# PEER value product rebuilt with tokens on the partitions in three PSUM banks, with a close time and dealing rates per layer

A Trainium2 kernel in Tile, reviewed for correctness before it was run.

## The reference

~~~python
import math
import jax, jax.numpy as jnp
from jax import lax
import numpy as np
D_MODEL = 1024
BATCH = 1
SEQ = 256
DEPTH = 2
N_MEM = 256
N_MIXERS = 2
D_MIX = D_MODEL
ML_HEADS = 4
ML_HEAD_DIM = 192
ML_WIDTH = ML_HEADS * ML_HEAD_DIM
ML_CHUNK = 64
RG_WIDTH = 768
RG_BLOCKS = 8
RG_BLOCK_DIM = RG_WIDTH // RG_BLOCKS
RG_CONV = 4
RG_C = 8.0
XA_HEADS = 4
XA_HEAD_DIM = 64
XA_WIDTH = XA_HEADS * XA_HEAD_DIM
PEER_HEADS = 8
PEER_KEYS = 128
PEER_EXPERTS = PEER_KEYS * PEER_KEYS
PEER_HALF = 128
PEER_QDIM = 2 * PEER_HALF
PEER_TOPK = 16
PEER_TOK_BLOCK = 128
DN_ALPHA = (2 * DEPTH) ** 0.25
DN_BETA = (8 * DEPTH) ** -0.25
LN_EPS = 1e-5
N_A = (DEPTH + 1) // 2
N_B = DEPTH // 2
ML_IN = 4 * ML_WIDTH + 2 * ML_HEADS + XA_WIDTH
RG_IN = 2 * RG_WIDTH + XA_WIDTH
kernel_name = "hybrid_mlstm_rglru_peer_deepnorm"
def layer_norm(x, g, b):
    xf = x.astype(jnp.float32)
    mu = jnp.mean(xf, axis=-1, keepdims=True)
    var = jnp.mean(jnp.square(xf - mu), axis=-1, keepdims=True)
    y = (xf - mu) * lax.rsqrt(var + LN_EPS) * g.astype(jnp.float32) + b.astype(jnp.float32)
    return y.astype(x.dtype)
def cross_attention(xq, mem, w_kv):
    B, S, _ = xq.shape
    M = mem.shape[1]
    q = xq.reshape(B, S, XA_HEADS, XA_HEAD_DIM).astype(jnp.float32)
    kv = (mem @ w_kv).astype(jnp.float32)
    k = kv[..., :XA_WIDTH].reshape(B, M, XA_HEADS, XA_HEAD_DIM)
    v = kv[..., XA_WIDTH:].reshape(B, M, XA_HEADS, XA_HEAD_DIM)
    s = jnp.einsum('bshd,bmhd->bhsm', q, k) * (XA_HEAD_DIM ** -0.5)
    p = jax.nn.softmax(s, axis=-1)
    o = jnp.einsum('bhsm,bmhd->bshd', p, v)
    return o.reshape(B, S, XA_WIDTH).astype(xq.dtype)
def mlstm_mixer(zm, b_gates, norm_g):
    B, S, _ = zm.shape
    H, dh, L = ML_HEADS, ML_HEAD_DIM, ML_CHUNK
    nc = S // L
    W = ML_WIDTH
    q, k, v, o, g = jnp.split(zm, [W, 2 * W, 3 * W, 4 * W], axis=-1)
    g = g.astype(jnp.float32) + b_gates.astype(jnp.float32)
    ig = g[..., :H]
    lf = jax.nn.log_sigmoid(g[..., H:])
    def to_chunks(t):
        return t.astype(jnp.float32).reshape(B, nc, L, H, dh).transpose(1, 0, 3, 2, 4)
    def gate_chunks(t):
        return t.reshape(B, nc, L, H).transpose(1, 0, 3, 2)
    qc = to_chunks(q)
    kc = to_chunks(k) * (dh ** -0.5)
    vc = to_chunks(v)
    causal = jnp.tril(jnp.ones((L, L), dtype=bool))
    def step(carry, inp):
        C, n, m = carry
        qq, kk, vv, ii, ff = inp
        b = jnp.cumsum(ff, axis=-1)
        dmat = b[..., :, None] - b[..., None, :] + ii[..., None, :]
        dmat = jnp.where(causal, dmat, -jnp.inf)
        inter = b + m[..., None]
        mj = jnp.maximum(jnp.max(dmat, axis=-1), inter)
        w = jnp.exp(dmat - mj[..., None])
        s = jnp.einsum('bhld,bhsd->bhls', qq, kk) * w
        sc = jnp.exp(inter - mj)
        num = sc[..., None] * jnp.einsum('bhld,bhde->bhle', qq, C) + jnp.einsum('bhls,bhse->bhle', s, vv)
        den = sc * jnp.einsum('bhld,bhd->bhl', qq, n) + jnp.sum(s, axis=-1)
        h = num / jnp.maximum(jnp.abs(den), jnp.exp(-mj))[..., None]
        bl = b[..., -1]
        gl = bl[..., None] - b + ii
        m_new = jnp.maximum(bl + m, jnp.max(gl, axis=-1))
        wg = jnp.exp(gl - m_new[..., None])
        decay = jnp.exp(bl + m - m_new)
        C_new = decay[..., None, None] * C + jnp.einsum('bhl,bhld,bhle->bhde', wg, kk, vv)
        n_new = decay[..., None] * n + jnp.einsum('bhl,bhld->bhd', wg, kk)
        return (C_new, n_new, m_new), h
    init = (jnp.zeros((B, H, dh, dh), jnp.float32), jnp.zeros((B, H, dh), jnp.float32),
            jnp.zeros((B, H), jnp.float32))
    _, hc = lax.scan(step, init, (qc, kc, vc, gate_chunks(ig), gate_chunks(lf)))
    h = hc.transpose(1, 0, 3, 2, 4).reshape(B, S, H, dh)
    mu = jnp.mean(h, axis=-1, keepdims=True)
    var = jnp.mean(jnp.square(h - mu), axis=-1, keepdims=True)
    hn = (h - mu) * lax.rsqrt(var + LN_EPS) * norm_g.astype(jnp.float32).reshape(H, dh)
    y = hn.reshape(B, S, W) * jax.nn.sigmoid(o.astype(jnp.float32))
    return y.astype(zm.dtype)
def rglru_mixer(zr, conv_w, conv_b, w_a, b_a, w_x, b_x, lam):
    B, S, _ = zr.shape
    gate = zr[..., :RG_WIDTH]
    xr = zr[..., RG_WIDTH:]
    xr = lax.conv_general_dilated(xr, conv_w[:, None, :], window_strides=(1,),
                                  padding=[(RG_CONV - 1, 0)],
                                  dimension_numbers=('NWC', 'WIO', 'NWC'),
                                  feature_group_count=RG_WIDTH) + conv_b
    xb = xr.reshape(B, S, RG_BLOCKS, RG_BLOCK_DIM)
    r = jax.nn.sigmoid((jnp.einsum('bsgi,gij->bsgj', xb, w_a).reshape(B, S, RG_WIDTH) + b_a).astype(jnp.float32))
    i = jax.nn.sigmoid((jnp.einsum('bsgi,gij->bsgj', xb, w_x).reshape(B, S, RG_WIDTH) + b_x).astype(jnp.float32))
    log_a = -RG_C * r * jax.nn.softplus(-lam.astype(jnp.float32))
    a = jnp.exp(log_a)
    u = jnp.sqrt(-jnp.expm1(2.0 * log_a)) * (i * xr.astype(jnp.float32))
    def combine(e1, e2):
        a1, b1 = e1
        a2, b2 = e2
        return a1 * a2, a2 * b1 + b2
    _, h = lax.associative_scan(combine, (a, u), axis=1)
    y = h * jax.nn.gelu(gate.astype(jnp.float32), approximate=False)
    return y.astype(zr.dtype)
def peer_ffn(x, w_q, subkeys, u_tab, v_tab):
    B, S, D = x.shape
    n = PEER_TOK_BLOCK
    xt = x.reshape((B * S) // n, n, D)
    sk = subkeys.astype(jnp.float32)
    def block(xb):
        q = (xb @ w_q).reshape(n, PEER_HEADS, 2, PEER_HALF).astype(jnp.float32)
        s = jnp.einsum('nhpc,pkc->nhpk', q, sk)
        sv, si = lax.top_k(s, PEER_TOPK)
        cand = sv[:, :, 0, :, None] + sv[:, :, 1, None, :]
        cand_id = si[:, :, 0, :, None] * PEER_KEYS + si[:, :, 1, None, :]
        fv, fi = lax.top_k(cand.reshape(n, PEER_HEADS, PEER_TOPK * PEER_TOPK), PEER_TOPK)
        eid = jnp.take_along_axis(cand_id.reshape(n, PEER_HEADS, PEER_TOPK * PEER_TOPK), fi, axis=-1)
        gw = jax.nn.softmax(fv, axis=-1)
        u = u_tab[eid]
        act = jax.nn.gelu(jnp.einsum('nhkd,nd->nhk', u, xb).astype(jnp.float32), approximate=False)
        coef = (gw * act).astype(x.dtype)
        return jnp.einsum('nhk,nhkd->nd', coef, v_tab[eid])
    y = lax.map(block, xt)
    return y.reshape(B, S, D)
def setup_inputs(seed: int = 0) -> dict:
    key = jax.random.key(seed)
    ks = jax.random.split(key, 24)
    D = D_MODEL
    nrm = jax.random.normal
    x = nrm(ks[0], (BATCH, SEQ, D), jnp.float32)
    mem = nrm(ks[1], (BATCH, N_MEM, D), jnp.float32)
    mlstm_w_in = nrm(ks[2], (N_A, D, ML_IN), jnp.float32) * D ** -0.5
    f_bias = jnp.linspace(3.0, 6.0, ML_HEADS, dtype=jnp.float32)
    mlstm_b_gates = jnp.concatenate([
        0.1 * nrm(ks[3], (N_A, ML_HEADS), jnp.float32),
        f_bias[None, :] + 0.1 * nrm(ks[4], (N_A, ML_HEADS), jnp.float32)], axis=-1)
    mlstm_norm_g = 1.0 + 0.02 * nrm(ks[5], (N_A, ML_WIDTH), jnp.float32)
    rglru_w_in = nrm(ks[6], (N_B, D, RG_IN), jnp.float32) * D ** -0.5
    rglru_conv_w = nrm(ks[7], (N_B, RG_CONV, RG_WIDTH), jnp.float32) * RG_CONV ** -0.5
    rglru_conv_b = 0.01 * nrm(ks[8], (N_B, RG_WIDTH), jnp.float32)
    rglru_w_a = nrm(ks[9], (N_B, RG_BLOCKS, RG_BLOCK_DIM, RG_BLOCK_DIM), jnp.float32) * RG_BLOCK_DIM ** -0.5
    rglru_b_a = 0.01 * nrm(ks[10], (N_B, RG_WIDTH), jnp.float32)
    rglru_w_x = nrm(ks[11], (N_B, RG_BLOCKS, RG_BLOCK_DIM, RG_BLOCK_DIM), jnp.float32) * RG_BLOCK_DIM ** -0.5
    rglru_b_x = 0.01 * nrm(ks[12], (N_B, RG_WIDTH), jnp.float32)
    a0 = jax.random.uniform(ks[13], (N_B, RG_WIDTH), jnp.float32, 0.9, 0.999)
    p = a0 ** (1.0 / RG_C)
    rglru_lam = jnp.log(p) - jnp.log1p(-p)
    xattn_w_kv = nrm(ks[14], (DEPTH, D, 2 * XA_WIDTH), jnp.float32) * D ** -0.5
    w_out = nrm(ks[15], (DEPTH, D_MIX, D), jnp.float32) * (D_MIX ** -0.5) * DN_BETA
    ln1_g = 1.0 + 0.02 * nrm(ks[16], (DEPTH, D), jnp.float32)
    ln1_b = 0.01 * nrm(ks[17], (DEPTH, D), jnp.float32)
    peer_w_q = nrm(ks[18], (DEPTH, D, PEER_HEADS * PEER_QDIM), jnp.float32) * D ** -0.5
    peer_subkeys = nrm(ks[19], (DEPTH, 2, PEER_KEYS, PEER_HALF), jnp.float32) * PEER_HALF ** -0.5
    peer_u = nrm(ks[20], (DEPTH, PEER_EXPERTS, D), jnp.float32) * D ** -0.5
    peer_v = nrm(ks[21], (DEPTH, PEER_EXPERTS, D), jnp.float32) * (D ** -0.5) * DN_BETA
    ln2_g = 1.0 + 0.02 * nrm(ks[22], (DEPTH, D), jnp.float32)
    ln2_b = 0.01 * nrm(ks[23], (DEPTH, D), jnp.float32)
    return {"x": x, "mem": mem,
            "mlstm_w_in": mlstm_w_in, "mlstm_b_gates": mlstm_b_gates, "mlstm_norm_g": mlstm_norm_g,
            "rglru_w_in": rglru_w_in, "rglru_conv_w": rglru_conv_w, "rglru_conv_b": rglru_conv_b,
            "rglru_w_a": rglru_w_a, "rglru_b_a": rglru_b_a, "rglru_w_x": rglru_w_x, "rglru_b_x": rglru_b_x,
            "rglru_lam": rglru_lam, "xattn_w_kv": xattn_w_kv, "w_out": w_out,
            "ln1_g": ln1_g, "ln1_b": ln1_b, "peer_w_q": peer_w_q, "peer_subkeys": peer_subkeys,
            "peer_u": peer_u, "peer_v": peer_v, "ln2_g": ln2_g, "ln2_b": ln2_b}
def reference(x, mem, mlstm_w_in, mlstm_b_gates, mlstm_norm_g, rglru_w_in, rglru_conv_w, rglru_conv_b,
              rglru_w_a, rglru_b_a, rglru_w_x, rglru_b_x, rglru_lam, xattn_w_kv, w_out,
              ln1_g, ln1_b, peer_w_q, peer_subkeys, peer_u, peer_v, ln2_g, ln2_b):
    for i in range(DEPTH):
        j = i // N_MIXERS
        if i % N_MIXERS == 0:
            z = x @ mlstm_w_in[j]
            hm = mlstm_mixer(z[..., :ML_IN - XA_WIDTH], mlstm_b_gates[j], mlstm_norm_g[j])
            xq = z[..., ML_IN - XA_WIDTH:]
        else:
            z = x @ rglru_w_in[j]
            hm = rglru_mixer(z[..., :RG_IN - XA_WIDTH], rglru_conv_w[j], rglru_conv_b[j],
                             rglru_w_a[j], rglru_b_a[j], rglru_w_x[j], rglru_b_x[j], rglru_lam[j])
            xq = z[..., RG_IN - XA_WIDTH:]
        ha = cross_attention(xq, mem, xattn_w_kv[i])
        mix = jnp.concatenate([hm, ha], axis=-1) @ w_out[i]
        x = layer_norm(DN_ALPHA * x + mix, ln1_g[i], ln1_b[i])
        y = peer_ffn(x, peer_w_q[i], peer_subkeys[i], peer_u[i], peer_v[i])
        x = layer_norm(DN_ALPHA * x + y, ln2_g[i], ln2_b[i])
    return x
_drawn_inputs = setup_inputs
def setup_inputs(seed=0):
    import zlib
    import numpy as np
    out = dict(_drawn_inputs(seed))
    spreads = {}
    factors = {'mlstm_norm_g': 8.0,
     'rglru_conv_b': 7.709,
     'rglru_b_a': 26.189,
     'rglru_b_x': 8.0,
     'ln1_b': 3.485,
     'peer_w_q': 7.494,
     'peer_subkeys': 7.453,
     'peer_u': 8.0,
     'peer_v': 7.474,
     'ln2_b': 3.601}
    for name, (base, spread) in spreads.items():
        noise = np.random.default_rng([zlib.crc32(name.encode()), seed]).standard_normal(out[name].shape)
        drawn = base * np.exp(spread * noise) if base else spread * noise
        out[name] = __import__('jax').numpy.asarray(drawn.astype(out[name].dtype))
    for name, factor in factors.items():
        out[name] = (out[name] * factor).astype(out[name].dtype)
    return out
~~~

## The kernel before

This version passed the check below.

Parts that the change does not touch are left out, as marked.

~~~python
import math
from contextlib import ExitStack
import concourse.bass as bass
import concourse.tile as tile
from concourse import mybir
F32 = mybir.dt.float32
F32R = mybir.dt.float32r
F16 = mybir.dt.float16
I32 = mybir.dt.int32
U32 = mybir.dt.uint32
AF = mybir.ActivationFunctionType
ALU = mybir.AluOpType
AX = mybir.AxisListType
PSUM = bass.MemoryType.PSUM
DRAM = bass.MemoryType.DRAM
P = 128
D = 1024
T = 256
DT = 8
ALPHA = 4.0 ** 0.25
EPS = 1e-5
GSCALE = 32768.0
N0 = 64
NEG = -1.0e30
SENT = -3.0e38
RAW_BUFS, HL_BUFS = 5, 3
POOL_COLS = 512
HALF_COLS = 384
STEP_US = 2.65
LATE = 4
EXTRA = 3
MIX_COLS = 0
GAP, GAP_R = 56, 8
FILL = (10, 5, 15)
EXTRAS = (EXTRA, 5)
NS = 64
N = T - NS
STEPS = N // 4
GROUPS = P // NS
CLOSE, ADD = 104, 110
RATES = (0.65, 0.85, 0.6, 0.52)
DOT = 1.28
SPLIT = 1.25
ROWS_BUFS = 4
PLAIN = "plain"
def plain(i):
    return i < 16 or i < 50 and i % 2 or N0 <= i < N0 + STEPS or i == P - 1
MEM1 = (109, 111, 113, 115, 117, 119, 121)
KV = (lambda n: 512 * n, lambda n: 512 * n + 256)
ORDER = (6, 7, 0, 1, 2, 3, 4, 5)
CAND = [(0, 1, 16, 0), (1, 1, 8, 16), (2, 1, 5, 24), (3, 1, 4, 29), (4, 1, 3, 33), (5, 3, 2, 36), (8, 8, 1, 42)]
NCAND = 50
ROWS = [(16, 16), (24, 8), (29, 5), (33, 4), (36, 3), (38, 2), (40, 2), (42, 2)]
TAIL0 = 42
LO, HI, ALL = slice(0, 64), slice(64, 128), slice(0, 128)
KMAP = [[(0, 0, ALL)], [(0, 1, LO), (1, 1, HI)], [(1, 0, ALL)], [(2, 0, ALL)], [(2, 1, LO), (3, 1, HI)], [(3, 0, ALL)]]
class Trunk:
    def __init__(self, ctx, tc, A, out):
        self.ctx, self.tc, self.nc, self.A, self.out = ctx, tc, tc.nc, A, out
        pool = lambda name, bufs=1, **k: ctx.enter_context(tc.tile_pool(name=name, bufs=bufs, **k))
        self.const = pool("const")
        self.raw = pool("raw", RAW_BUFS)
        self.hl = pool("hl", HL_BUFS)
        self.small = pool("small", 2)
        self.half_v = pool("half_v", space=DRAM).tile([P, 512], F32, name="half_v")
        self.ps = pool("ps", 8, space=PSUM)
        self.items = []
        self.st = None
        self.flip = False
        self.sides = []
        self.n_load = self.n_split = self.n_got = self.n_flight = 0
        self.kept = {}
        self.loaded, self.split = {}, {}
    def bank(self):
        return self.ps.tile([P, 512], F32, name="bank")
    def copy(self, dst, src, scale=1.0):
        self.flip = not self.flip
        if self.flip:
            self.nc.scalar.activation(dst, src, AF.Copy, scale=scale)
        elif scale == 1.0:
            self.nc.vector.tensor_copy(dst, src)
        else:
            self.nc.vector.tensor_scalar(dst, src, scale, None, op0=ALU.mult)
    def add(self, ap, n, dest=None, keep=None, cuts=1):
        self.items.append((ap, n, dest, keep, [slice(i * n // cuts, (i + 1) * n // cuts) for i in range(cuts)]))
    def pump(self, upto):
        nc = self.nc
        upto = min(upto, len(self.items))
        while self.n_split < upto:
# ... lines 90 to 94 left out
            if keep is not None:
                self.kept[keep] = r
                continue
            if dest is PLAIN:
                self.split[i] = (r, None)
                continue
            if type(dest) is int:
                h, l = self.extra[dest]
            elif dest is None:
                h = self.hl.tile([P, D], F32R, name="wH")[:, :n]
                l = self.hl.tile([P, D], F32R, name="wL")[:, :n]
            else:
                h, l = dest()
            for c in cuts:
                (nc.vector.tensor_copy if self.cast_dve else nc.scalar.copy)(h[:, c], r[:, c])
            k = n if getattr(dest, "pool", False) else min(n, self.pool_cols)
            if len(cuts) > 1:
                for c in cuts:
                    e = (nc.vector, nc.gpsimd)[c.start > 0]
                    e.tensor_sub(l[:, c], r[:, c], h[:, c].bitcast(F32))
                k = n
            elif k and self.chained:
                nc.vector.tensor_sub(l[:, k:], r[:, k:], h[:, k:].bitcast(F32))
                k += 2
                nc.gpsimd.tensor_sub(l[:, :k], r[:, :k], h[:, :k].bitcast(F32))
                k = n
            elif k:
                nc.gpsimd.tensor_sub(l[:, :k], r[:, :k], h[:, :k].bitcast(F32))
            if k < n:
                rest = lambda l=l, r=r, h=h, c=slice(k, n): nc.vector.tensor_sub(l[:, c], r[:, c], h[:, c].bitcast(F32))
                self.put_off(rest) if self.put_off else rest()
            self.split[i] = (h, l)
            self.n_flight -= getattr(dest, "stage", None) is None
            self.load(len(self.items))
    def load(self, upto):
        while self.n_load < upto:
# ... lines 131 to 134 left out
            r = stage() if stage else self.raw.tile([P, D], F32, name="raw")[:, :n]
# ... lines 136 to 143 left out
    def release(self, *names):
        for n in names:
            del self.kept[n]
            self.n_flight -= 1
        self.load(len(self.items))
    def next(self, ahead=HL_BUFS):
# ... lines 150 to 158 left out
        self.tick()
        return self.split.pop(i)
    def beside(self, gen):
        self.sides.append(gen)
    def tick(self):
        for g in list(self.sides):
            if next(g, self) is self:
                self.sides.remove(g)
# ... lines 167 to 170 left out
    put_off = ahead = spare = None
    chained = False
    cast_dve = False
    def mm3(self, out, sH, sL, mH, mL, start, stop):
        mm = self.nc.tensor.matmul
        mm(out, sH, mH, start=start, stop=False, skip_group_check=True)
        mm(out, sH, mL, start=False, stop=False, skip_group_check=True)
        mm(out, sL, mH, start=False, stop=stop, skip_group_check=True)
    def proj_t(self, ntile, mov):
        mH, mL = mov
        banks = [self.bank() for _ in range((ntile + 1) // 2)]
        for dt in range(DT):
            h, l = self.next()
            for j in range(ntile):
                c = slice(j * P, (j + 1) * P)
                self.mm3(banks[j // 2][:, (j % 2) * T:(j % 2 + 1) * T], h[:, c], l[:, c],
                         mH[:, dt, :], mL[:, dt, :], dt == 0 and j % 2 == 0, dt == DT - 1)
        return banks
    def proj_n(self, splits, stat, order=range(DT), tail=0, extra=EXTRA, hook=(-1, None)):
        sH, sL = stat
        parts = [splits, (512, 256, 256) if tail else splits]
        banks = [[self.bank() for _ in p] for p in parts]
        late = []
        def products(tt, k, late):
            t = slice(tt * P, (tt + 1) * P)
            w = parts[tt][k]
            c0 = sum(parts[tt][:k])
            for n_, dt_, (h, l) in late:
                self.mm3(banks[tt][k][:, :w], sH[:, dt_, t], sL[:, dt_, t], h[:, c0:c0 + w], l[:, c0:c0 + w],
                         n_ == 0, n_ == last[tt])
        n_ring = DT - 2 - extra
        last = (DT - 1, DT - 1 - n_ring if tail else DT - 1)
        for n, dt in enumerate(order):
            if n == hook[0]:
                hook[1]()
            late.append((n, dt, self.next(min(HL_BUFS + min(n, extra), DT - n) if tail else HL_BUFS)))
            if n + 1 > DT - tail and n + 1 < DT:
                continue
            if tail and n + 1 == DT:
                break
            for tt in range(2):
                for k in range(len(parts[tt])):
                    products(tt, k, late)
            late = []
        if not tail:
            return banks
        ln = self.norm(banks, False, True)
        if tail == DT:
# ... lines 219 to 233 left out
    def idle(self, n):
        b = self.bank()
        for _ in range(n):
            self.nc.tensor.transpose(b[:, :P], self.ident, self.ident)
    def split_to(self, dH, dL, src, cast=None):
        (cast or self.nc.scalar.copy)(dH, src)
        self.nc.vector.tensor_sub(dL, src, dH.bitcast(F32))
    def fp32(self, out, lhsT, rhs, start=True, stop=True):
        self.nc.tensor.matmul(out, lhsT, rhs, start=start, stop=stop, skip_group_check=True)
    def constants(self):
        nc, A, c = self.nc, self.A, self.const
        self.xHL = c.tile([P, DT, 2 * T], F32R, name="xHL")
        self.xH, self.xL = self.xHL[:, :, :T], self.xHL[:, :, T:]
        self.x = c.tile([P, 2, D], F32, name="x")
        self.cp = c.tile([P, 6, 8], F32, name="cp")
        self.c8 = c.tile([P, 6], F32, name="c8")
        self.n8 = c.tile([P, 6], F32, name="n8")
        tmp = self.tc.tile_pool(name="setup", bufs=1)
        w = tmp.__enter__()
        ji = w.tile([P, P], I32, name="ji")
        nc.gpsimd.iota(ji, pattern=[[1, P]], base=0, channel_multiplier=-1)
        self.ident_r = c.tile([P, P], F32R, name="ident")
        self.ident = self.ident_r.bitcast(F32)
        nc.vector.tensor_scalar(self.ident_r, ji, 0.0, None, op0=ALU.is_equal)
        fi = w.tile([P, P], I32, name="fi")
        nc.gpsimd.iota(fi, pattern=[[1, P]], base=0, channel_multiplier=0)
        self.iota2 = c.tile([P, P, 2], F16, name="iota2")
        nc.vector.tensor_copy(self.iota2, fi.unsqueeze(2).to_broadcast([P, P, 2]))
        self.tiny = c.tile([P, 1], F32, name="tiny")
        nc.vector.memset(self.tiny, 2.0e-35)
        self.eps = c.tile([P, 1], F32, name="eps")
        nc.vector.memset(self.eps, EPS)
        tmp.__exit__(None, None, None)
    def norm(self, y, last, early, fill=False):
# ... lines 268 to 273 left out
        st = self.st = self.st or self.small.tile([P, 2, 4, 6], F32, name="st", bufs=1)
        self.st = None
        mv = self.small.tile([P, 2, 2], F32, name="mv", bufs=1)
        rs = self.small.tile([P, 2], F32, name="rs", bufs=1)
        nm = self.small.tile([P, 2], F32, name="nm", bufs=1)
        Q = 256
# ... lines 280 to 316 left out
        def store(eng, tt, q, n):
            qs = slice(q * Q, (q + n) * Q)
            eng.dma_start(self.out[tt * P:(tt + 1) * P, qs], x[:, tt, qs])
        def turn(tt, q, n, late=None):
            p = self.bank()
            for j in range(2 * n):
# ... lines 323 to 437 left out
    def mem_k(self, kb, dts, at, h, l):
        mH, mL = self.mem
        for n, dt in enumerate(dts):
            for j in range(2):
                o = at(n) + j * P
                self.mm3(kb[:, j * T:(j + 1) * T], h[:, o:o + P], l[:, o:o + P], mH[:, dt, :], mL[:, dt, :],
                         dt == 0 and j == 0, dt == DT - 1)
    def mem_v(self, vb, dts, at, h, l, first=0, last=DT - 1):
        mH, mL = self.mem
        for n, dt in enumerate(dts):
# ... lines 448 to 452 left out
    def keep_k(self, kb):
        for e in range(2):
            es = slice(e * 64, (e + 1) * 64)
            self.copy(self.kmT[es, e], kb[es, :].rearrange("p (a b) -> p a b", a=2))
    def keep_v(self, vb, part=None):
        four = lambda a: a.rearrange("p (m h d) -> p m h d", m=2, h=4)
        for e in range(2):
# ... lines 460 to 471 left out
    def xattn_scores(self, w, xqT):
        nc = self.nc
        self.pr = w.tile([P, 4, 2, T], F32, name="pr")
        mx = w.tile([P, 2, 4], F32, name="mx")
        sm = w.tile([P, 2, 4], F32, name="sm")
# ... lines 477 to 502 left out
        return softmax()
    def xattn_turn(self, h, copy):
        p = self.bank()
        for m in range(2):
# ... lines 507 to 517 left out
    def mem_dest(self, w, m):
        self.kmT = w.tile([P, 2, 2, T], F32, name="kmT")
        self.vm = w.tile([P, 2, 4, P], F32, name="vm")
        self.nc.gpsimd.memset(self.kmT, 0.0)
        self.nc.gpsimd.memset(self.vm, 0.0)
        self.mem = (m.tile([P, DT, T], F32R, name="memH"), m.tile([P, DT, T], F32R, name="memL"))
    def flat2(self, t, k):
        return t[:, 2 * k:2 * k + 2, :].rearrange("p a b -> p (a b)")
    def mlstm_layer(self):
        nc, tc, A = self.nc, self.tc, self.A
        with ExitStack() as ctx:
            w = ctx.enter_context(tc.tile_pool(name="mix0", bufs=1))
            w.tile([P, 104], F32, name="gap0")
            self.mem_dest(w, w)
            w.tile([P, 80], F32, name="gap")
            self.mixH = w.tile([P, DT, T], F32R, name="mixH")
            self.mixL = w.tile([P, DT, T], F32R, name="mixL")
            self.extra = [(w.tile([P, D], F32R, name=f"eH{i}"), w.tile([P, D], F32R, name=f"eL{i}"))
                          for i in range(EXTRA)]
            self.qT = qT = w.tile([P, 8, T], F32, name="qT")
            bg = w.tile([4, 2], F32, name="bg")
            X = (self.xH, self.xL)
            self.pump(3)
            nc.sync.dma_start(bg, A["b_gates"])
            so = w.tile([P, 2, 768], F32, name="so")
            maskn = w.tile([P, P], F32, name="maskn")
# ... lines 544 to 546 left out
            kT = w.tile([P, 4, 2, T], F32, name="kT")
            nc.gpsimd.memset(kT[:, :, 1, :], 0.0)
            rt = w.tile([64, T], F32, name="rt")
            nc.gpsimd.memset(rt, 0.0)
            v1 = w.tile([P, 2, 4, 193], F32, name="v1")
            nc.gpsimd.memset(v1[:, :, :, 192:193], 1.0)
            g2 = w.tile([4, 2, T], F32, name="g2")
            gt = w.tile([4, 6, T], F32, name="gt")
            M = w.tile([4, T], F32, name="M")
            row = ctx.enter_context(tc.tile_pool(name="row", bufs=1, space=DRAM)).tile([4, T], F32, name="row")
            pw = w.tile([P, 4, 384], F32, name="pw")
            s6 = w.tile([P, 4, 6], F32, name="s6")
# ... lines 559 to 619 left out
            ng = w.tile([P, 768], F32, name="ng")
# ... lines 621 to 631 left out
            ac = w.tile([P, 2, 4], F32, name="ac")
            em = w.tile([P, 2, 4], F32, name="em")
# ... lines 634 to 638 left out
            for h in range(4):
                parts = [(part, tl) for tl in range(6) for hh, part, _ in KMAP[tl] if hh == h]
                S = self.bank()
# ... lines 642 to 657 left out
            w.tile([P, 8], F32, name="gap_v")
            self.values1 = [w.tile([P, D], F32R, name=f"vals{z}") for z in "HL"]
# ... lines 660 to 666 left out
            hn = w.tile([P, 2, 768], F32, name="hn")
            def head_norm():
                st = w.tile([P, 2, 4, 6], F32, name="st0")
                mv = w.tile([P, 2, 4, 2], F32, name="mv0")
                dn = w.tile([P, 2, 4], F32, name="dn")
                sc = w.tile([P, 2, 4], F32, name="sc")
                r2 = w.tile([P, 2, 4], F32, name="r2")
# ... lines 674 to 703 left out
            for k in range(2):
                for tt in range(2):
                    ks = slice(k * 384, (k + 1) * 384)
                    nc.scalar.activation(so[:, tt, ks], ob[tt][k][:, :384], AF.Sigmoid)
                    nc.vector.tensor_mul(hn[:, tt, ks], hn[:, tt, ks], so[:, tt, ks])
            def turn():
                for k in range(3):
                    p = self.bank()
# ... lines 712 to 727 left out
    def rglru_layer(self):
        nc, tc, A = self.nc, self.tc, self.A
        with ExitStack() as ctx:
            bctx = ctx.enter_context(ExitStack())
            w = ctx.enter_context(tc.tile_pool(name="mix1", bufs=1))
            w.tile([P, GAP_R], F32, name="gap")
            self.extra = [(w.tile([P, D], F32R, name=f"eH{i}"), w.tile([P, D], F32R, name=f"eL{i}"))
                          for i in range(EXTRAS[1])]
            self.mixH = w.tile([P, DT, T], F32R, name="mixH")
            self.mixL = w.tile([P, DT, T], F32R, name="mixL")
            cp = self.cp
            X = (self.xH, self.xL)
# ... lines 740 to 742 left out
            junk = w.tile([P, 1], F32, name="junk")
# ... lines 744 to 753 left out
            blk = bctx.enter_context(tc.tile_pool(name="blocks", bufs=1, side="right"))
            wbH, wbL = [blk.tile([P, 28, P], F32R, name=f"wb{z}") for z in "HL"]
            blk.tile([P, GAP_R], F32, name="gap_r")
            xctx = ctx.enter_context(ExitStack())
            conv_p = xctx.enter_context(tc.tile_pool(name="conv", bufs=1))
            xp = conv_p.tile([P, 6, T + 4], F32, name="xp")
            xqT = conv_p.tile([P, 2, T], F32, name="xqT")
# ... lines 761 to 804 left out
            w2 = ctx.enter_context(tc.tile_pool(name="lru", bufs=1))
            rr = w2.tile([P, 2, 6, T], F32, name="rr")
            aa = w2.tile([P, 6, T], F32, name="aa")
            th = w2.tile([P, 6, T], F32, name="th")
# ... lines 809 to 911 left out
    def routing(self, w, tt):
        nc = self.nc
        sv, si, tmp = self.sv[tt], self.si[tt], self.tmp
        sf = w.tile([P, 8, 2, 16], F16, name="sf")
        nc.vector.tensor_copy(sf, si)
        yield 0.3
        cand = w.tile([P, 8, NCAND], F32, name="cand")
# ... lines 919 to 924 left out
        fv = w.tile([P, 8, 16], F32, name="fv")
        fi = w.tile([P, 8, 16], U32, name="fidx")
# ... lines 927 to 929 left out
        gw = w.tile([P, 8, 16], F32, name="gw")
        gsum = w.tile([P, 8], F32, name="gsum")
        nc.vector.tensor_sub(gw, fv, fv[:, :, 0:1].to_broadcast([P, 8, 16]))
        nc.scalar.activation(gw, gw, AF.Exp)
        ff = w.tile([P, P], F16, name="ff")
        nc.vector.tensor_copy(ff, fi.rearrange("p a b -> p (a b)"))
        yield 0.6
        ge = w.tile([P, 2, 8, P], F16, name="ge")
        ab = w.tile([P, 2, P], F16, name="ab")
        over = w.tile([P, P], F16, name="over")
# ... lines 940 to 949 left out
        ef = w.tile([P, 2, P], F32, name="ef")
        for z in range(2):
            eq = w.tile([P, 8, 16, 16], F16, name="eq")
# ... lines 953 to 968 left out
        def done():
# ... lines 970 to 978 left out
            gs = w.tile([P, n, 4], F32, name="gs")
# ... lines 980 to 985 left out
    def lists(self, w, ef, gw):
        nc = self.nc
        rs = slice(P - NS, P)
        pk = w.tile([P, GROUPS, 2, NS], F32, name="pk")
# ... lines 990 to 995 left out
    def gather(self, name, n, to):
        rows = self.A[name].rearrange("a i p d -> (a i p) d")
        self.nc.gpsimd.indirect_dma_start(to, None, rows, bass.IndirectOffsetOnAxis(ap=self.lot[:, 0, n:n + 1].bitcast(I32), axis=0))
    def few(self, rows, sums, coefs, acc):
        nc = self.nc
        rep, ring = self.rep, len(rows)
# ... lines 1002 to 1007 left out
        for k in range(2 * NS):
# ... lines 1009 to 1020 left out
            yield
    def deal(self, few, rate):
        self.credit += rate
        if self.credit >= 1.0:
            next(few, None)
            self.credit -= 1.0
    def onehots(self, j):
        nc = self.nc
        oh = self.ohp.tile([P, 3, 2, P, 2], F16, name="oh")
# ... lines 1030 to 1052 left out
    def low(self, g):
        b = self.lows.tile([P, T], F32R, name="low")
        self.nc.scalar.copy(b[:, :N], g[:, N:2 * N])
        return b
    def fold(self, g, b):
        self.nc.tensor.matmul(g[:, :N], self.ident_r, b[:, :N], start=False, stop=True, skip_group_check=True)
    def finish(self, lo, hi, j, g, wp):
        nc = self.nc
        t0 = 4 * j
# ... lines 1062 to 1066 left out
        wv = wp.rearrange("p (t e) -> p e t", t=4)
        ts = slice(t0, t0 + 4)
        n = j if lead else j + 1
        if n < P - N0:
            nc.scalar.activation(hi[:, n:, ts], wv[:, N0 + n:, :], AF.Copy, scale=1.0 / GSCALE)
        nc.vector.scalar_tensor_tensor(lo[:, :, ts], wv[:, :N0, :], 1.0 / GSCALE, lo[:, :, ts],
                                       op0=ALU.mult, op1=ALU.mult)
        nc.vector.scalar_tensor_tensor(hi[:, :n, ts], wv[:, N0:N0 + n, :], 1.0 / GSCALE,
                                       hi[:, :n, ts], op0=ALU.mult, op1=ALU.mult)
    def gated(self, hi, j, t0, g):
        nc = self.nc
        gl = g[:, :N]
        if t0 < N:
            nc.scalar.activation(hi[:, j, t0:], gl[:, t0:], AF.Gelu)
        if t0:
            nc.scalar.activation(gl[:, :t0], gl[:, :t0], AF.Gelu)
            nc.vector.tensor_mul(hi[:, j, :t0], hi[:, j, :t0], gl[:, :t0])
    def peer_layer(self, layer):
        nc, tc, A = self.nc, self.tc, self.A
        self.layer = layer
        with ExitStack() as ctx:
            wg = ctx.enter_context(tc.tile_pool(name=f"wglo{layer}", bufs=1))
            self.i12T = wg.tile([P, T // 4, 2, 4], F16, name="i12T")
            self.gT = wg.tile([P, T // 4, 2, 4], F16, name="gT")
            wg.tile([P, 8], F32, name="gap")
            self.xF = wg.tile([P, DT, N], F32, name="xF")
            self.credit, self.listed = 0.0, False
            self.lows = ctx.enter_context(tc.tile_pool(name=f"lows{layer}", bufs=1))
            ctx.enter_context(tc.tile_pool(name=f"gap{layer}", bufs=1)).tile([P, 120], F32, name="gap")
            right = ctx.enter_context(ExitStack())
            lo = right.enter_context(tc.tile_pool(name=f"lo{layer}", bufs=1, side="right")).tile([P, N0, N], F32,
                                                                                               name="wglo")
            sp = right.enter_context(tc.tile_pool(name=f"few{layer}", bufs=1, side="right"))
            self.rep = sp.tile([P, D], F32, name="rep")
            rows = [sp.tile([P, D], F32, name=f"row{n}") for n in range(ROWS_BUFS)]
            self.lot = sp.tile([P, 2, NS], F32, name="lot")
            sums = sp.tile([P, NS], F32, name="sums")
            coefs = sp.tile([P, NS], F32, name="coefs")
            flat = lambda t, b: t[:, b:b + 6, :].rearrange("p a b -> p (a b)")[:, :D]
            last = []
            few = self.few(rows, sums, coefs, last)
            self.pool_cols = POOL_COLS
            if layer:
                self.pool_cols = 0
                def on():
# ... lines 1112 to 1114 left out
            with ExitStack() as rctx:
                w = rctx.enter_context(tc.tile_pool(name=f"rt{layer}", bufs=1))
                sk = w.tile([P, 2, P], F32, name="sk")
                nc.scalar.dma_start(sk, A["skT"][layer])
                self.iotac = w.tile([P, 16, 16], F16, name="iotac")
                self.edge = w.tile([P, 8, P], F16, name="edge")
                self.wide = w.tile([P, 8, P], F16, name="wide")
                self.sv = [w.tile([P, 8, 2, 16], F32, name=f"sv{tt}") for tt in range(2)]
                self.si = [w.tile([P, 8, 2, 16], U32, name=f"sidx{tt}") for tt in range(2)]
                self.tmp = w.tile([P, 4, P], F32, name="tmp")
                qT = w.tile([P, 16, T], F32, name="qT")
                ss = [w.tile([P, 16, P], F32, name=f"s{tt}") for tt in range(2)]
                def route():
                    nc.vector.tensor_copy(self.iotac, self.iota2[:, :16, 0:1].to_broadcast([P, 16, 16]))
                    for r, (t0, n) in enumerate(ROWS):
                        nc.gpsimd.memset(self.edge[:, r], float(t0))
                        nc.gpsimd.memset(self.wide[:, r], float(n))
# ... lines 1132 to 1148 left out
                    for side in (self.keys16(w, 0, ss[0], range(4, 8)), self.routing(w, 0)):
                        for c in side:
                            yield c
                            n += 1
                            if n == LATE:
                                first()
                                self.listed = True
                                yield 2.2
                    for _ in range(LATE):
                        yield STEP_US
                    self.ready()
                def room():
                    dots = DOT * RATES[0] * self.listed
                    if self.items[self.n_split - 1][2] is PLAIN:
                        return 2.6 - dots
                    return 2.3 if self.pool_cols == D else 2.35 - SPLIT - dots
                def paced():
                    budget = 0.0
# ... lines 1167 to 1175 left out
                self.beside(whole())
                self.asked = False
                for gq in range(2):
                    qb = self.proj_t(8, (self.xH, self.xL))
                    for b in range(4):
                        o = 8 * gq + 2 * b
                        nc.scalar.copy(qT[:, o:o + 2, :].rearrange("p a b -> p (a b)"), qb[b])
                    if gq == 0:
                        def wait():
# ... lines 1185 to 1187 left out
                    else:
                        self.asked = True
                for k in range(GROUPS):
                    nc.sync.dma_start(self.rep[k * NS:(k + 1) * NS], self.x[P - NS:, 1, :])
                g = []
                for i in range(N0 + 2):
                    if i < N0:
                        g.append(self.u_step())
                        if self.listed:
                            self.deal(few, RATES[0])
                    if 0 < i <= N0 and not plain(i - 1):
                        self.fold(g[i - 1], self.low(g[i - 1]))
                    if i > 1:
                        nc.scalar.activation(lo[:, i - 2, :], g[i - 2][:, :N], AF.Gelu)
                self.finish_sides()
            hi_p = ctx.enter_context(tc.tile_pool(name=f"wghi{layer}", bufs=1))
            hi = hi_p.tile([P, P - N0, N], F32, name="wghi")
            last += [flat(hi, 8), flat(hi, 14)]
            nj = P - N0
            with ExitStack() as octx:
                self.ohp = octx.enter_context(tc.tile_pool(name=f"oh{layer}", bufs=2))
                oh = self.onehots(0)
                def scatter():
                    wp = self.bank()
                    for q in range(4):
                        qs = slice(q * P, (q + 1) * P)
                        for z in (0, 1):
                            nc.tensor.matmul(wp[:, qs], oh[:, 2, q // 2, :, q % 2], oh[:, z, q // 2, :, q % 2], start=z == 0,
                                             stop=z == 1, skip_group_check=True)
                    return wp
                g = []
                for j in range(nj - 1):
                    g.append((self.u_step(), scatter() if j < STEPS else None))
                    if j and not plain(N0 + j - 1):
                        self.fold(g[j - 1][0], self.low(g[j - 1][0]))
                    if j > 1:
                        self.finish(lo, hi, j - 2, *g[j - 2])
                    if j + 1 < STEPS:
                        oh = self.onehots(j + 1)
                    self.deal(few, RATES[1 + (j >= STEPS)])
            cp = ctx.enter_context(tc.tile_pool(name=f"cp{layer}", bufs=HL_BUFS))
            cp.tile([P, GAP], F32, name="gap", bufs=1)
            kept = HL_BUFS - 1
            block = lambda i: lo[:, i, :] if i < N0 else hi[:, i - N0, :]
            def coef(i):
                cc = cp.tile([P, 512], F32R, name="cc")
                self.split_to(cc[:, :N], cc[:, N:2 * N], block(i))
                return cc
            cs = [coef(0), coef(1)]
            g.append((self.u_step(), None))
            self.fold(g[-2][0], self.low(g[-2][0]))
            for j in range(nj - 3, nj):
                self.finish(lo, hi, j, *g[j])
            y = [self.bank() for _ in range(DT)]
            x, mm = self.x, nc.tensor.matmul
            late = []
            def products(s, part):
                c = slice(s * P, (s + 1) * P)
                for i_, (h, l), cc in part:
                    if i_ >= P - kept:
                        self.mm3(y[s][:, :N], h[:, c], l[:, c], cc[:, :N], cc[:, N:2 * N], False, False)
                        continue
                    mm(y[s][:, :2 * N], h[:, c], cc[:, :2 * N], start=i_ == 0, stop=False, skip_group_check=True)
                    mm(y[s][:, :N], l[:, c], cc[:, :N], start=False, stop=False, skip_group_check=True)
            for i in range(P):
                late.append((i, self.next(min(HL_BUFS, P - i)), cs.pop(0)))
                if i + 2 == CLOSE:
                    for _ in few:
                        pass
                    nc.sync.dma_start(last[1][P - NS:], last[0][:NS])
                    right.close()
                    if layer == 0:
                        kv = self.later.enter_context(tc.tile_pool(name="kv1", bufs=1, side="right"))
                        self.memctx = self.later.enter_context(ExitStack())
                        m = self.memctx.enter_context(tc.tile_pool(name="mem1", bufs=1, side="right"))
                        self.wb = kv.tile([P, 28, P], F32, name="wb")
                        self.mem_dest(kv, m)
                        m.tile([P, 80], F32, name="gap")
                        self.kvw = [(m.tile([P, D], F32R, name=f"kH{c}"), m.tile([P, D], F32R, name=f"kL{c}"))
                                    for c in range(3)]
                        self.part_v = m.tile([P, 512], F32, name="half")
                if i + 2 < P:
                    cs.append(coef(i + 2))
                if layer == 0 and i == MEM1[0]:
                    nc.sync.dma_start(self.part_v, self.half_v)
                if i > 1:
                    self.deal(few, RATES[3])
                if i == ADD:
                    rs = slice(P - NS, P)
                    xs = self.x[rs, 1]
                    nc.vector.scalar_tensor_tensor(xs, xs, ALPHA, last[0][rs], op0=ALU.mult, op1=ALU.add)
                    nc.vector.tensor_add(xs, xs, last[1][rs])
                if i + 1 > P - kept:
                    continue
                for s in range(DT):
                    products(s, list(late))
                late = []
            self.pool_cols = MIX_COLS
            st = self.st = self.small.tile([P, 2, 4, 6], F32, name="st", bufs=1)
            turned = [None] * 4
            def turn(s):
                q, k = divmod(s, 2)
                if k == 0:
                    turned[q] = self.bank()
                nc.tensor.transpose(turned[q][:, k * P:(k + 1) * P], hi[:, s, :P], self.ident)
                nc.tensor.transpose(turned[q][:N - P, T + k * P:T + (k + 1) * P], hi[:, s, P:N], self.ident)
            def onto(q, c0=0, n=T):
                for tt, m in enumerate((P, N - P)):
                    xs = x[:m, tt, q * T + c0:q * T + c0 + n]
                    nc.vector.scalar_tensor_tensor(xs, xs, ALPHA, turned[q][:m, tt * T + c0:tt * T + c0 + n],
                                                   op0=ALU.mult, op1=ALU.add)
            def count(q):
                for tt in range(2):
                    nc.vector.bn_stats(st[:, tt, q, :], x[:, tt, q * T:(q + 1) * T])
            for s in range(DT):
                nc.scalar.copy(self.xHL[:, s, :N], y[s][:, N:2 * N])
            for s in range(DT):
                products(s, late)
                self.fold(y[s], self.xHL[:, s])
                nc.scalar.copy(hi[:, s, :], y[s][:, :N])
                if s == 1:
                    turn(0)
                elif s == 2:
                    turn(1), onto(0), count(0)
                elif s > 2:
                    turn(s - 1)
                if s in (4, 6):
                    onto(s // 2 - 1), count(s // 2 - 1)
            onto(3, 0, P)
            turn(DT - 1), onto(3, P, P), count(3)
            if layer:
                for _ in self.norm(None, True, False):
                    pass
                right.close()
                return
            nc.scalar.dma_start(self.wb, A["rg_blk"])
            kb, self.vb = self.bank(), self.bank()
            def memory():
                for d in (0, 2):
                    yield self.mem_k(kb, (d, d + 1), lambda n: 256 * (d + n), *self.kvw[0])
                for c in (1, 2):
                    yield self.mem_k(kb, (2 * c + 2, 2 * c + 3), KV[0], *self.kvw[c])
                self.keep_k(kb)
                for c in (1, 2):
                    yield self.mem_v(self.vb, (2 * c + 2, 2 * c + 3), KV[1], *self.kvw[c], 4)
            for _ in self.norm(None, False, False, memory()):
                pass
    def plan(self):
        A = self.A
        def w(name, n, dts=range(DT)):
            for dt in dts:
                self.add(A[name][dt], n)
        def part(name, dst, k):
            fl = lambda t: t[:, 2 * k:2 * k + 2, :].rearrange("p a b -> p (a b)")
            to = lambda: (fl(dst()[0]), fl(dst()[1]))
            to.pool = True
            self.add(A[name][k], 512, to)
        def first(name):
            w(name, 1024, range(3))
            for k in range(4):
                part("memT", lambda: self.mem, k)
                w(name, 1024, (3 + k,))
            w(name, 1024, (7,))
        def norm(n, layer):
            for k in "gb":
                ap = A[f"{n}_{k}"][layer]
                self.add(bass.AP(tensor=ap.tensor, offset=ap.offset, ap=[[0, P], [1, D]]), D, None, k)
        def tail(layer):
            for i, dt in enumerate(ORDER):
                self.add(A["w_out"][layer, dt], D, i - 2 if 0 <= i - 2 < EXTRAS[layer] else None)
            if layer == 0:
                self.add(A["w1kv"][0], D, lambda: self.values1)
            norm("ln1", layer)
            for g in range(2):
                for dt in range(DT):
                    self.add(A["w_q"][layer, g, dt], D)
            for i in range(P):
                self.add(A["u"][layer, i], D, PLAIN if plain(i) else None)
            for i in range(P):
                self.add(A["v"][layer, i], D)
                if layer == 0 and i in MEM1:
                    k = MEM1.index(i)
                    if k < 4:
                        part("memT", lambda: self.mem, k)
                    else:
                        self.add(A["w1kv"][k - 3], D, lambda c=k - 4: self.kvw[c])
            norm("ln2", layer)
        for dt in range(DT):
            to = lambda dt=dt: (self.xH[:, dt, :], self.xL[:, dt, :])
# ... lines 1377 to 1404 left out
def layout(inp):
# ... lines 1406 to 1408 left out
    o = {}
    rows = lambda w: w.reshape(DT, P, w.shape[-1])
    o["x"] = c(a["x"][0].reshape(2, P, D).transpose(1, 0, 2))
    tr = lambda z: c(z.reshape(T, 4, 2, P).transpose(1, 3, 2, 0).reshape(4, P, 512))
# ... lines 1413 to 1415 left out
    W = 768
# ... lines 1417 to 1454 left out
    for n in ("ln1_g", "ln1_b", "ln2_g", "ln2_b"):
        o[n] = a[n]
    return o
def kernel(**inputs):
    import numpy as _np
# ... lines 1460 to 1462 left out
    from concourse.bass_utils import run_bass_kernel_spmd as _run
    nc = _bacc.Bacc("TRN2", target_bir_lowering=False, num_devices=1)
    arrays, args = {}, {}
    for name, a in layout(inputs).items():
        a = _np.ascontiguousarray(a)
        arrays[f"in_{name}_dram"] = a
        args[name] = nc.dram_tensor(f"in_{name}_dram", a.shape, _mybir.dt.from_np(a.dtype), kind="ExternalInput").ap()
    out = nc.dram_tensor("out_0_dram", (T, D), F32, kind="ExternalOutput").ap()
    with _tile.TileContext(nc) as tc:
        tile_trunk(tc, args, out)
    r = _run(nc, [arrays], core_ids=[0])
    return r.results[0]["out_0_dram"].reshape(1, T, D)
~~~

## The change

The product of the coefficients with the value table now uses the coefficients as the stationary operand and streams the value rows. It therefore yields token-major sums that go straight onto the residual, without the final transposes and fold. The first 128 tokens take two banks of 512 columns, and the other 64 tokens share one bank for both column halves. LayerNorm statistics are taken over 512 columns at a time. The gathered path for the last 64 tokens gets its own close time per layer and retuned rates, and its addition is cut into four pieces.

~~~diff
--- before.py
+++ after.py
@@ -36,10 +36,10 @@
 NS = 64
 N = T - NS
 STEPS = N // 4
 GROUPS = P // NS
-CLOSE, ADD = 104, 110
-RATES = (0.65, 0.85, 0.6, 0.52)
+CLOSES = (104, 118)
+RATES = (0.65, 0.9, 0.65, (0.5, 0.43))
 DOT = 1.28
 SPLIT = 1.25
 ROWS_BUFS = 4
 PLAIN = "plain"
@@ -1237,22 +1237,28 @@
             g.append((self.u_step(), None))
             self.fold(g[-2][0], self.low(g[-2][0]))
             for j in range(nj - 3, nj):
                 self.finish(lo, hi, j, *g[j])
-            y = [self.bank() for _ in range(DT)]
+            y0, y1 = [self.bank() for _ in range(2)], self.bank()
             x, mm = self.x, nc.tensor.matmul
+            close = CLOSES[layer]
             late = []
-            def products(s, part):
-                c = slice(s * P, (s + 1) * P)
-                for i_, (h, l), cc in part:
-                    if i_ >= P - kept:
-                        self.mm3(y[s][:, :N], h[:, c], l[:, c], cc[:, :N], cc[:, N:2 * N], False, False)
-                        continue
-                    mm(y[s][:, :2 * N], h[:, c], cc[:, :2 * N], start=i_ == 0, stop=False, skip_group_check=True)
-                    mm(y[s][:, :N], l[:, c], cc[:, :N], start=False, stop=False, skip_group_check=True)
+            def terms(h, l, cc):
+                return (cc[:, :N], h), (cc[:, :N], l), (cc[:, N:2 * N], h)
+            def tile0(k, part):
+                for i_, hl, cc in part:
+                    for n_, (c, v) in enumerate(terms(*hl, cc)):
+                        mm(y0[k], c[:, :P], v[:, 512 * k:512 * k + 512], start=i_ == n_ == 0, stop=(i_, n_) == (P - 1, 2),
+                           skip_group_check=True)
+            def tile1(part):
+                for i_, hl, cc in part:
+                    for n_, (c, v) in enumerate(terms(*hl, cc)):
+                        for k in range(2):
+                            mm(y1[0:NS], c[:, P:N], v[:, 512 * k:512 * k + 512], start=i_ == n_ == 0,
+                               stop=(i_, n_) == (P - 1, 2), skip_group_check=True)
             for i in range(P):
                 late.append((i, self.next(min(HL_BUFS, P - i)), cs.pop(0)))
-                if i + 2 == CLOSE:
+                if i + 2 == close:
                     for _ in few:
                         pass
                     nc.sync.dma_start(last[1][P - NS:], last[0][:NS])
                     right.close()
@@ -1270,52 +1276,34 @@
                     cs.append(coef(i + 2))
                 if layer == 0 and i == MEM1[0]:
                     nc.sync.dma_start(self.part_v, self.half_v)
                 if i > 1:
-                    self.deal(few, RATES[3])
-                if i == ADD:
-                    rs = slice(P - NS, P)
-                    xs = self.x[rs, 1]
-                    nc.vector.scalar_tensor_tensor(xs, xs, ALPHA, last[0][rs], op0=ALU.mult, op1=ALU.add)
-                    nc.vector.tensor_add(xs, xs, last[1][rs])
+                    self.deal(few, RATES[3][layer])
+                if 0 <= i - close - 2 < 4:
+                    z, k = divmod(i - close - 2, 2)
+                    rs, ks = slice(P - NS, P), slice(512 * k, 512 * k + 512)
+                    xs = x[rs, 1, ks]
+                    nc.vector.scalar_tensor_tensor(xs, xs, 1.0 if z else ALPHA, last[z][rs, ks], op0=ALU.mult, op1=ALU.add)
                 if i + 1 > P - kept:
                     continue
-                for s in range(DT):
-                    products(s, list(late))
+                if i % 2:
+                    tile0(0, late), tile0(1, late), tile1(late)
+                else:
+                    tile1(late), tile0(0, late), tile0(1, late)
                 late = []
             self.pool_cols = MIX_COLS
-            st = self.st = self.small.tile([P, 2, 4, 6], F32, name="st", bufs=1)
-            turned = [None] * 4
-            def turn(s):
-                q, k = divmod(s, 2)
-                if k == 0:
-                    turned[q] = self.bank()
-                nc.tensor.transpose(turned[q][:, k * P:(k + 1) * P], hi[:, s, :P], self.ident)
-                nc.tensor.transpose(turned[q][:N - P, T + k * P:T + (k + 1) * P], hi[:, s, P:N], self.ident)
-            def onto(q, c0=0, n=T):
-                for tt, m in enumerate((P, N - P)):
-                    xs = x[:m, tt, q * T + c0:q * T + c0 + n]
-                    nc.vector.scalar_tensor_tensor(xs, xs, ALPHA, turned[q][:m, tt * T + c0:tt * T + c0 + n],
-                                                   op0=ALU.mult, op1=ALU.add)
-            def count(q):
-                for tt in range(2):
-                    nc.vector.bn_stats(st[:, tt, q, :], x[:, tt, q * T:(q + 1) * T])
-            for s in range(DT):
-                nc.scalar.copy(self.xHL[:, s, :N], y[s][:, N:2 * N])
-            for s in range(DT):
-                products(s, late)
-                self.fold(y[s], self.xHL[:, s])
-                nc.scalar.copy(hi[:, s, :], y[s][:, :N])
-                if s == 1:
-                    turn(0)
-                elif s == 2:
-                    turn(1), onto(0), count(0)
-                elif s > 2:
-                    turn(s - 1)
-                if s in (4, 6):
-                    onto(s // 2 - 1), count(s // 2 - 1)
-            onto(3, 0, P)
-            turn(DT - 1), onto(3, P, P), count(3)
+            st = self.st = self.small.tile([P, 2, 2, 6], F32, name="st", bufs=1)
+            def onto(tt, k, src):
+                xs = x[:src.shape[0], tt, 512 * k:512 * k + 512]
+                nc.vector.scalar_tensor_tensor(xs, xs, ALPHA, src, op0=ALU.mult, op1=ALU.add)
+            def count(tt, k):
+                nc.vector.bn_stats(st[:, tt, k, :], x[:, tt, 512 * k:512 * k + 512])
+            tile1(late)
+            for k in range(2):
+                onto(1, k, y1[NS * k:NS * k + NS]), count(1, k)
+            for k in range(2):
+                tile0(k, late)
+                onto(0, k, y0[k]), count(0, k)
             if layer:
                 for _ in self.norm(None, True, False):
                     pass
                 right.close()
~~~

## The check

The check is the build for the chip, then a run in the instruction-level simulator with its race detector on. The run must end, and the outputs must be finite and agree with the reference within bounds. The ways it can end:

A. it passes
B. a data race: two accesses to the same memory (SBUF, PSUM or DRAM) that nothing orders, a PSUM bank conflict among them
C. a semaphore race: a wait that different increments can meet, or an increment or clear that is not ordered with a wait and can change what the wait sees
D. deadlock or hang: instructions wait on each other for ever, whether the build finds the cycle, the simulator stops, or the run times out
E. NaN or inf turns up in an output or on the way
F. wrong values: finite, but they differ from the reference by more than the check allows
G. a read of memory that was never written or still holds another tile's data, or an access out of bounds
H. the build refuses the kernel: no space, an operand or instruction that the hardware rules do not allow, or a check of the builder such as low-precision accumulation
I. the chip stops the program with an error

## The review, before the run

**PSUM, first token tile.** `y0` is two banks, each `[128, 512]` fp32, which fills one 2 KiB bank. `tile0` writes `y0[k]` from `c[:, :P]` and `v[:, 512 * k:512 * k + 512]`. `start=i_ == n_ == 0` holds once per bank, at block 0 and term 0. The three terms are high·high, high·low and low·high, as in `mm3`. Safe.

**PSUM, second token tile (least trust).** `c[:, P:N]` has 192 − 128 = 64 columns, so each product fills 64 partitions by 512 columns.
- Two column halves can share one bank only if they sit on different partitions. The reader assumes exactly that: `onto(1, k, y1[NS * k:NS * k + NS])` takes partitions 0–63 for k = 0 and 64–127 for k = 1.
- The writer is `mm(y1[0:NS], c[:, P:N], v[:, 512 * k:512 * k + 512], ...)`. Its destination does not contain `k`, so both halves go to partitions 0–63.
- No other line writes `y1`. Over 128 blocks × 3 terms × 2 halves, 768 matmuls hit partitions 0–63 and none hits 64–127.
- The read for k = 1 therefore covers 64 × 512 words that this tile never wrote. The slot comes from the eight-deep `bank` tag, whose earlier holders (`u_step`, `scatter`) are long released, so those bytes belong to an earlier tile. The simulator refuses such a read.
- The k = 0 half is wrong as well. At block 0, term 0, the k = 1 matmul also carries `start=True` and overwrites the k = 0 product. After that, both column halves accumulate into one sum. This would show only as wrong values at the output, while the bad read comes earlier, at the end of layer 0.

**Ordering around `y1`.** `onto(1, 0, ...)` waits for the last `tile1(late)`, and the k = 1 read follows on the same VectorE queue. PE does not write the bank afterwards, so no bank collision is expected.

**Bank count and deadlock.** Three accumulators replace eight. At i = 0 the code writes `y1` first and then `y0`; the `g` banks are already consumed by `finish`. No slot cycle.

**Kept blocks.** `kept` is 2, so blocks 126 and 127 stay in `late` and are used after the loop by `tile1(late)` and `tile0(k, late)`. Three `hl` slots cover this. The stop flag falls on block 127, term 2.

**Gathered path.** Closing happens at i = 102 or 116. The additions run at i = close + 2 … close + 5, which is 106–109 and 120–123, all below 128. `divmod` gives z = 0, 0, 1, 1 and k = 0, 1, 0, 1, so ALPHA is applied once per column half. `last` lives in `hi` blocks 8–19, whose coefficients are cut by i = 81. The body of `few` is not shown; only its final result seems to go there, and the new rates move its progress by a few steps. `for _ in few` drains the rest before the DMA. `lo` is last read near i = 61, so the later close in layer 1 is harmless.

**Statistics.** `st` becomes `[P, 2, 2, 6]`, and 512-column `bn_stats` fills both entries per tile. `norm` is mostly left out, but it takes the handed-over `st`. Rows 64–127 of tile 1 are complete before `count(1, k)`. Small risk.

**Operands.** The k = 1 addition reads PSUM at partition 64 and SBUF at partition 0. The Trainium skill's VectorE page describes the refusal of differing start partitions for SBUF inputs, and here only one input is in SBUF. Small build risk.

**Races.** Tile places the semaphores, and the change adds no manual synchronisation.

Chances: A 2%, B 1%, C 0.5%, D 1%, E 4%, F 6%, G 82%, H 3%, I 0.5%.

Forecast: G

## The result

The version read memory that it had not written, or went out of bounds.

~~~text
RuntimeError: Attempt to read data for psum tensor bank_6027 (id: 250) accessed memory that's potentially conflicting with
  - bank_2392 (line 75, 
~~~

## Why

The reader and the writer of `y1` disagree about which partitions hold the second column half of tokens 128 to 191.

The reader takes one half from each half of the bank: `onto(1, k, y1[NS * k:NS * k + NS])`. With `NS = 64` this is partitions 0–63 for k = 0 and 64–127 for k = 1.

The writer uses one destination for both halves: `mm(y1[0:NS], c[:, P:N], v[:, 512 * k:512 * k + 512], ...)`. Only the moving slice depends on `k`. Over a layer's value pass this is 128 blocks × 3 terms × 2 halves = 768 matmuls. All of them go to partitions 0–63, and no line writes partitions 64–127 of this tile.

The order of events follows from the code:

1. A `bank` slot that earlier tiles have used goes to `y1` at its first matmul, in trip i = 0.
2. The value pass fills only partitions 0–63.
3. After the loop, `tile1(late)` adds blocks 126 and 127, again to partitions 0–63.
4. `onto(1, 0, ...)` reads bytes that this tile wrote.
5. `onto(1, 1, ...)` reads 64 partitions × 512 columns whose bytes were last written by an earlier holder.

This matches the message, which reports a read of psum tensor `bank_6027` meeting memory of `bank_2392`. The "line 75" beside `bank_2392` is `return self.ps.tile([P, 512], F32, name="bank")` when lines are counted back from the first marked gap. The earlier tile therefore came from `bank()`, as `y1` does.

The same line also damages the values. At block 0, term 0, both halves carry `start=True`, so the k = 1 product overwrites the k = 0 product. Every later product of either half then adds to the same 64 × 512 words. Both halves of the sum would be wrong even if the read were allowed.

No repair is shown. The smallest one (not run) is to let the destination follow `k`:

`mm(y1[NS * k:NS * k + NS], c[:, P:N], v[:, 512 * k:512 * k + 512], ...)`

This is a cure and does not merely silence the check. Each half gets its own 64 partitions, so the reader's slice is written. Each `start` would also act on its own two quadrants, 0–1 for k = 0 and 2–3 for k = 1. By the Trainium skill's page on PSUM, groups in different quadrants of one bank are independent. Zeroing the bank first would only quiet the read: the halves would still be summed together.

The following have no part in this fault: `CLOSES`, `RATES`, the four-piece addition of `last`, `tile0`, and the statistics over 512 columns. `tile0` writes each of its banks in full.

The evidence leaves some things open. The message is cut off and does not tie `bank_6027` to `y1` by name. It does not say which layer was running, though layer 0 comes first in code order. Whether the rest of the change, including the hidden body of `norm` with the smaller `st`, passes once this is mended is not shown.

## On a chip

Yes, by the code and the Trainium skill's page on PSUM, though no chip run is shown. PSUM keeps old data, so the k = 1 half would add an earlier tile's leftovers to `x`, while the k = 0 half would add a mixture of both column halves. The output would be wrong, and the fault by itself would raise no error.

## The review in hindsight

The review's forecast and the cause it named were right; the run stopped at this fault, so it does not test all of the review's other judgements. The deciding step was to set the reader's slice `y1[NS * k:NS * k + NS]` against the writer's destination `y1[0:NS]` and note "Its destination does not contain `k`". It then counted all 768 matmuls onto partitions 0–63.

It also ordered the two symptoms correctly. The mixing of the halves is finite and would show only in the output, while the read of partitions 64–127 is refused when it happens. That separated letter G from letter F.

The review placed the failure at the end of layer 0. That follows from code order, but the message does not confirm it.

## What to carry to other kernels

When one PSUM bank is divided between several results, write down for each result the partitions and columns that its matmuls write and those that its reader takes, and compare the two lists. A loop whose variable moves the input slice but not the destination deserves a stop. It is right for a sum over that variable, but where the reader expects separate results, they pile onto one place and another place stays unwritten. Check the `start` flags in the same pass, because on the chip a second `start` onto the same words discards the first product without any error. A `start` on other columns of the same bank and quadrants is a hazard too: it clears the written-bits of a group still open there, whose next product then overwrites its partial sum.
